# Start-up of the input projection: first weight load, sum of squares for the first norm, the slots of the early evictions and gates, and queue order of the gate-table zero fill

A Trainium2 kernel in Tile, reviewed for correctness before it was run.

## The reference

~~~python
import math
import jax, jax.numpy as jnp
from jax import lax
import numpy as np
D_MODEL = 2048
BATCH = 1
SEQ = 256
DEPTH = 1
N_META = 16
EPS = 1e-6
HEAD_DIM = 64
N_Q_HEADS = 16
N_KV_HEADS = 2
GROUP = N_Q_HEADS // N_KV_HEADS
WINDOW = 128
BLOCK = 128
Q_DIM = N_Q_HEADS * HEAD_DIM
KV_DIM = N_KV_HEADS * HEAD_DIM
LRU_WIDTH = 1024
LRU_BLOCKS = 16
LRU_BW = LRU_WIDTH // LRU_BLOCKS
CONV_W = 4
LRU_C = 8.0
IN_DIM = Q_DIM + 2 * KV_DIM + 2 * LRU_WIDTH
MIX_DIM = Q_DIM + LRU_WIDTH
PEER_HEADS = 8
N_KEYS = 128
N_EXPERTS = N_KEYS * N_KEYS
PEER_TOPK = 16
PEER_DK = 256
PEER_DK_HALF = PEER_DK // 2
PEER_CHUNK = 128
kernel_name = "hymba_swa_rglru_peer_block"
def rmsnorm(x, g):
    xf = x.astype(jnp.float32)
    y = xf * lax.rsqrt(jnp.mean(xf * xf, axis=-1, keepdims=True) + EPS)
    return (y * g.astype(jnp.float32)).astype(x.dtype)
def sink_softmax(s, mask, sink_b):
    s = jnp.where(mask, s, -1e30)
    sink = jnp.broadcast_to(sink_b, s.shape[:-1] + (1,))
    p = jax.nn.softmax(jnp.concatenate([s, sink], axis=-1), axis=-1)
    return p[..., :-1]
def window_attention(q, k, v, sinks):
    B, T, _ = q.shape
    S = T - N_META
    nb = S // BLOCK
    scale = HEAD_DIM ** -0.5
    q = q.reshape(B, T, N_KV_HEADS, GROUP, HEAD_DIM)
    k = k.reshape(B, T, N_KV_HEADS, HEAD_DIM)
    v = v.reshape(B, T, N_KV_HEADS, HEAD_DIM)
    sink_hg = sinks.astype(jnp.float32).reshape(N_KV_HEADS, GROUP)
    qm, qr = q[:, :N_META], q[:, N_META:]
    km, kr = k[:, :N_META], k[:, N_META:]
    vm, vr = v[:, :N_META], v[:, N_META:]
    s_m = jnp.einsum('bqhgd,bkhd->bhgqk', qm, km).astype(jnp.float32) * scale
    mask_m = jnp.tril(jnp.ones((N_META, N_META), bool))
    p_m = sink_softmax(s_m, mask_m, sink_hg[None, :, :, None, None])
    o_m = jnp.einsum('bhgqk,bkhd->bqhgd', p_m.astype(v.dtype), vm).reshape(B, N_META, Q_DIM)
    qb = qr.reshape(B, nb, BLOCK, N_KV_HEADS, GROUP, HEAD_DIM)
    kp = jnp.pad(kr, ((0, 0), (BLOCK, 0), (0, 0), (0, 0))).reshape(B, nb + 1, BLOCK, N_KV_HEADS, HEAD_DIM)
    vp = jnp.pad(vr, ((0, 0), (BLOCK, 0), (0, 0), (0, 0))).reshape(B, nb + 1, BLOCK, N_KV_HEADS, HEAD_DIM)
    k_meta = jnp.broadcast_to(km[:, None], (B, nb, N_META, N_KV_HEADS, HEAD_DIM))
    v_meta = jnp.broadcast_to(vm[:, None], (B, nb, N_META, N_KV_HEADS, HEAD_DIM))
    k_all = jnp.concatenate([k_meta, kp[:, :-1], kp[:, 1:]], axis=2)
    v_all = jnp.concatenate([v_meta, vp[:, :-1], vp[:, 1:]], axis=2)
    s_r = jnp.einsum('bnqhgd,bnkhd->bnhgqk', qb, k_all).astype(jnp.float32) * scale
    q_coord = jnp.arange(BLOCK)[:, None] + BLOCK
    k_coord = jnp.arange(2 * BLOCK)[None, :]
    dist = q_coord - k_coord
    band = (dist >= 0) & (dist < WINDOW)
    valid = (jnp.arange(nb)[:, None] > 0) | (k_coord >= BLOCK)
    mask_r = jnp.concatenate([jnp.ones((nb, BLOCK, N_META), bool),
                              band[None] & valid[:, None, :]], axis=-1)
    p_r = sink_softmax(s_r, mask_r[None, :, None, None], sink_hg[None, None, :, :, None, None])
    o_r = jnp.einsum('bnhgqk,bnkhd->bnqhgd', p_r.astype(v.dtype), v_all).reshape(B, S, Q_DIM)
    return jnp.concatenate([o_m, o_r], axis=1)
def rglru_branch(xb, gate, conv_w, conv_b, w_r, b_r, w_i, b_i, lam):
    B, T, W = xb.shape
    xp = jnp.pad(xb, ((0, 0), (CONV_W - 1, 0), (0, 0)))
    xc = conv_b
    for tap in range(CONV_W):
        xc = xc + conv_w[tap] * xp[:, tap:tap + T]
    xh = xc.reshape(B, T, LRU_BLOCKS, LRU_BW)
    r = jax.nn.sigmoid(jnp.einsum('btnc,ncd->btnd', xh, w_r) + b_r).reshape(B, T, W)
    i = jax.nn.sigmoid(jnp.einsum('btnc,ncd->btnd', xh, w_i) + b_i).reshape(B, T, W)
    log_a = LRU_C * r.astype(jnp.float32) * jax.nn.log_sigmoid(lam.astype(jnp.float32))
    a = jnp.exp(log_a)
    mult = jnp.sqrt(-jnp.expm1(2.0 * log_a))
    bx = mult * (i * xc).astype(jnp.float32)
    def combine(left, right):
        a_l, b_l = left
        a_r, b_r_ = right
        return a_l * a_r, a_r * b_l + b_r_
    _, h = lax.associative_scan(combine, (a, bx), axis=1)
    return (jax.nn.gelu(gate) * h.astype(xb.dtype))
def peer(x2d, w_q, sub_keys, u_tab, v_tab):
    n_tok, D = x2d.shape
    pad = (-n_tok) % PEER_CHUNK
    xp = jnp.pad(x2d, ((0, pad), (0, 0))).reshape(-1, PEER_CHUNK, D)
    def one_block(xc):
        q = (xc @ w_q).reshape(PEER_CHUNK, PEER_HEADS, 2, PEER_DK_HALF)
        s = jnp.einsum('chpd,hpkd->chpk', q, sub_keys).astype(jnp.float32)
        top_s, top_i = lax.top_k(s, PEER_TOPK)
        cand = top_s[:, :, 0, :, None] + top_s[:, :, 1, None, :]
        best_s, best_c = lax.top_k(cand.reshape(PEER_CHUNK, PEER_HEADS, PEER_TOPK * PEER_TOPK), PEER_TOPK)
        i1 = jnp.take_along_axis(top_i[:, :, 0], best_c // PEER_TOPK, axis=-1)
        i2 = jnp.take_along_axis(top_i[:, :, 1], best_c % PEER_TOPK, axis=-1)
        experts = i1 * N_KEYS + i2
        g = jax.nn.softmax(best_s, axis=-1)
        u = u_tab[experts]
        act = jax.nn.gelu(jnp.einsum('chkd,cd->chk', u, xc))
        v = v_tab[experts]
        return jnp.einsum('chk,chkd->cd', (g * act.astype(jnp.float32)).astype(v.dtype), v)
    out = lax.map(one_block, xp)
    return out.reshape(-1, D)[:n_tok]
def setup_inputs(seed: int = 0) -> dict:
    key = jax.random.key(seed)
    ks = jax.random.split(key, 24)
    f32 = jnp.float32
    def nrm(k, shape, scale):
        return jax.random.normal(k, shape, f32) * scale
    def gain(k, shape):
        return 1.0 + 0.02 * jax.random.normal(k, shape, f32)
    u_a = jax.random.uniform(ks[10], (DEPTH, LRU_WIDTH), f32, 0.9, 0.999)
    sig_l = u_a ** (1.0 / LRU_C)
    lru_lambda = jnp.log(sig_l) - jnp.log1p(-sig_l)
    return {
        "x": jax.random.normal(ks[0], (BATCH, SEQ, D_MODEL), f32),
        "meta_tokens": nrm(ks[1], (N_META, D_MODEL), 1.0),
        "norm_mix_g": gain(ks[2], (DEPTH, D_MODEL)),
        "w_in": nrm(ks[3], (DEPTH, D_MODEL, IN_DIM), D_MODEL ** -0.5),
        "b_in": nrm(ks[4], (DEPTH, IN_DIM), 0.02),
        "sinks": nrm(ks[5], (DEPTH, N_Q_HEADS), 0.5),
        "conv_w": nrm(ks[6], (DEPTH, CONV_W, LRU_WIDTH), CONV_W ** -0.5),
        "conv_b": nrm(ks[7], (DEPTH, LRU_WIDTH), 0.02),
        "w_r": nrm(ks[8], (DEPTH, LRU_BLOCKS, LRU_BW, LRU_BW), LRU_BW ** -0.5),
        "b_r": nrm(ks[9], (DEPTH, LRU_BLOCKS, LRU_BW), 0.02),
        "w_i": nrm(ks[11], (DEPTH, LRU_BLOCKS, LRU_BW, LRU_BW), LRU_BW ** -0.5),
        "b_i": nrm(ks[12], (DEPTH, LRU_BLOCKS, LRU_BW), 0.02),
        "lru_lambda": lru_lambda,
        "gn_attn_g": gain(ks[13], (DEPTH, Q_DIM)),
        "gn_lru_g": gain(ks[14], (DEPTH, LRU_WIDTH)),
        "w_out": nrm(ks[15], (DEPTH, MIX_DIM, D_MODEL), MIX_DIM ** -0.5),
        "norm_ffn_g": gain(ks[16], (DEPTH, D_MODEL)),
        "peer_wq": nrm(ks[17], (DEPTH, D_MODEL, PEER_HEADS * PEER_DK), D_MODEL ** -0.5),
        "peer_sub_keys": nrm(ks[18], (DEPTH, PEER_HEADS, 2, N_KEYS, PEER_DK_HALF), PEER_DK_HALF ** -0.5),
        "peer_u": nrm(ks[19], (DEPTH, N_EXPERTS, D_MODEL), D_MODEL ** -0.5),
        "peer_v": nrm(ks[20], (DEPTH, N_EXPERTS, D_MODEL), 0.5),
        "final_norm_g": gain(ks[21], (D_MODEL,)),
    }
def reference(x, meta_tokens, norm_mix_g, w_in, b_in, sinks, conv_w, conv_b, w_r, b_r, w_i, b_i,
              lru_lambda, gn_attn_g, gn_lru_g, w_out, norm_ffn_g, peer_wq, peer_sub_keys,
              peer_u, peer_v, final_norm_g):
    B = x.shape[0]
    meta = jnp.broadcast_to(meta_tokens[None].astype(x.dtype), (B, N_META, D_MODEL))
    h = jnp.concatenate([meta, x], axis=1)
    T = h.shape[1]
    split_at = [Q_DIM, Q_DIM + KV_DIM, Q_DIM + 2 * KV_DIM, Q_DIM + 2 * KV_DIM + LRU_WIDTH]
    for l in range(DEPTH):
        hn = rmsnorm(h, norm_mix_g[l])
        proj = hn @ w_in[l] + b_in[l]
        q, k, v, xb, gate = jnp.split(proj, split_at, axis=-1)
        o_attn = window_attention(q, k, v, sinks[l])
        o_lru = rglru_branch(xb, gate, conv_w[l], conv_b[l], w_r[l], b_r[l], w_i[l], b_i[l],
                             lru_lambda[l])
        mixed = jnp.concatenate([rmsnorm(o_attn, gn_attn_g[l]), rmsnorm(o_lru, gn_lru_g[l])], axis=-1)
        h = h + mixed @ w_out[l]
        hn = rmsnorm(h, norm_ffn_g[l]).reshape(B * T, D_MODEL)
        h = h + peer(hn, peer_wq[l], peer_sub_keys[l], peer_u[l], peer_v[l]).reshape(B, T, D_MODEL)
    y = rmsnorm(h, final_norm_g)
    return y[:, N_META:]
_drawn_inputs = setup_inputs
def setup_inputs(seed=0):
    import zlib
    import numpy as np
    out = dict(_drawn_inputs(seed))
    spreads = {}
    factors = {'sinks': 7.096, 'b_r': 5.897, 'b_i': 4.55, 'final_norm_g': 2.764}
    for name, (base, spread) in spreads.items():
        noise = np.random.default_rng([zlib.crc32(name.encode()), seed]).standard_normal(out[name].shape)
        drawn = base * np.exp(spread * noise) if base else spread * noise
        out[name] = __import__('jax').numpy.asarray(drawn.astype(out[name].dtype))
    for name, factor in factors.items():
        out[name] = (out[name] * factor).astype(out[name].dtype)
    return out
~~~

## The kernel before

This version passed the check below.

Parts that the change does not touch are left out, as marked.

~~~python
from contextlib import ExitStack
import concourse.bass as bass
import concourse.tile as tile
from concourse import mybir
from concourse.masks import make_identity
from concourse._compat import with_exitstack
from concourse.ap import dram_disjoint_views
F32 = mybir.dt.float32
F32R = mybir.dt.float32r
BF16 = mybir.dt.bfloat16
I32 = mybir.dt.int32
U32 = mybir.dt.uint32
AF = mybir.ActivationFunctionType
ALU = mybir.AluOpType
AX = mybir.AxisListType
PSUM = bass.MemoryType.PSUM
DRAM = bass.MemoryType.DRAM
D = 2048
KD = 16
NM = 16
S = 256
T = NM + S
EPS = 1e-6
NEG = -1e30
LOW = -3.0e38
NKEY = 128
NH = 8
TOPK = 16
DATA = mybir.DependencyInfo(mybir.DependencyClass.Sync, mybir.DependencyReason.DATA)
G1, G2, CW, CB, BR, BI, LAM, GNR, GNA, BIN = 0, 16, 32, 64, 72, 80, 88, 96, 104, 112
NPAR = 138
XB, KB_, VB, QB, GB = 0, 8, 9, 10, 18
NBS = [16, 8, 5, 4, 3, 2, 2, 2]
OFFS = [0, 16, 24, 29, 33, 36, 38, 40]
NCAND = 50
NEXP = NKEY * NKEY
ROW = 4 * 128
NLEAD2 = 2
NLIST = NKEY - NLEAD2
S0, M0, DO, BO, S1, M1 = range(6)
HALVES = ((0,), (0,), (0, 1), (0, 1), (1,), (1,))
CAPS = (17, 13, 13, 34, 17, 13)
BASES = (0, 17, 30, 43, 77, 94)
ONCE = (S0, DO, S1)
NT = 107
AHEAD = 5
LOOK = 2
NLEAD = 3
NS1 = 1
SQ = 28
GM = 41
RB = 3
PUMP = 1200.0
@with_exitstack
def trunk_kernel(ctx, tc, hT_d, par_d, sink_d, fg_d, win_d, wr_d, wi_d, wout_d, wq_d, sk_d, u_d, v_d, out_d):
    nc = tc.nc
    V, SC, PE, GP = nc.vector, nc.scalar, nc.tensor, nc.gpsimd
    cst = ctx.enter_context(tc.tile_pool(name="cst", bufs=1))
    st = ctx.enter_context(tc.tile_pool(name="st", bufs=5))
    dr = ctx.enter_context(tc.tile_pool(name="dr", bufs=1, space=DRAM))
    h2_d = dr.tile([128, KD, S], F32, name="h2_d")
    wg_d = nc.dram_tensor("wg_d", (NEXP + 1, ROW), F32, kind="Internal").ap()
    act_v, *gate_v = dram_disjoint_views(wg_d, 3)
    ps_x = ExitStack()
    ps = ps_x.enter_context(tc.tile_pool(name="ps", bufs=4, space=PSUM))
    par = cst.tile([128, NPAR], F32, name="par")
    ident = cst.tile([128, 128], F32, name="ident")
    iota = cst.tile([128, 128], F32, name="iota")
    ones = cst.tile([128, 128], F32, name="ones")
    epsc = cst.tile([128, 1], F32, name="epsc")
    c8 = cst.tile([128, 8], F32, name="c8")
    rs2c = cst.tile([128, 2], F32, name="rs2c")
    sinks = cst.tile([128, 16], F32, name="sinks")
    prow = cst.tile([128, 1], F32, name="prow")
    def pcol(base, i):
        return par[:, base + i:base + i + 1]
    def bcast(ap, shape):
        return ap.to_broadcast(shape)
    items = []
    later = {}
    box = {}
    def add(src, fn):
        items.append((src, fn))
        return len(items) - 1
    def at(slot, fn):
        later.setdefault(slot, []).append(fn)
    def load(src):
        raw = st.tile([128, 1024], F32, tag="raw", name="raw", bufs=RB)
        box["ld"] = nc.sync.dma_start(raw, src)
        return raw
    def split(raw):
        out = []
        for i in range(2):
            r = raw[:, 512 * i:512 * i + 512]
            hi = st.tile([128, 512], F32R, tag="hi", name="hi")
            box["hi"] = SC.activation(hi, r, AF.Copy)
            lo = st.tile([128, 512], F32R, tag="lo", name="lo")
            box["lo"] = V.tensor_tensor(lo, r, hi.bitcast(F32), ALU.subtract)
            out.append((hi, lo))
        return out
    def mm_half(acc, parts, xh, xl, k0, first, last):
        for k in range(8):
            hi, lo = parts[k // 4]
            c = slice(128 * (k % 4), 128 * (k % 4) + 128)
            PE.matmul(acc, hi[:, c], xh[:, k0 + k, :], start=first and k == 0, stop=False)
            PE.matmul(acc, hi[:, c], xl[:, k0 + k, :], start=False, stop=False)
            PE.matmul(acc, lo[:, c], xh[:, k0 + k, :], start=False, stop=last and k == 7)
    def mm_pair(acc, parts, x, k0, first, last):
        for k in range(8):
            hi, lo = parts[k // 4]
            c = slice(128 * (k % 4), 128 * (k % 4) + 128)
            PE.matmul(acc, hi[:, c], x[:, k0 + k].rearrange("p h t -> p (h t)"), start=first and k == 0, stop=False)
            PE.matmul(acc[:, S:], lo[:, c], x[:, k0 + k, 0, :], start=False, stop=last and k == 7)
    def acc_tile():
        return ps.tile([128, 512], F32, tag="acc", name="acc", bufs=4)
    def aux_tile():
        return ps.tile([128, 512], F32, tag="aux", name="aux", bufs=4)
# ... lines 118 to 139 left out
    def rstd_row(ssq, n, width, dst, pool):
        p = aux_tile()
        PE.matmul(p[:, :n], ones, ssq, start=True, stop=True)
        sd = pool.tile([128, T], F32, tag="sd", name="sd", bufs=1)
# ... lines 144 to 146 left out
    f2 = f2x.enter_context(tc.tile_pool(name="f2", bufs=1))
    f1 = f1x.enter_context(tc.tile_pool(name="f1", bufs=1))
    f0 = f0x.enter_context(tc.tile_pool(name="f0", bufs=1))
    hT = f2.tile([128, KD, T], F32, tag="t3", name="hT")
    xgh = f0.tile([128, KD, T], F32R, name="xgh")
    xgl = f0.tile([128, KD, T], F32R, name="xgl")
    rstd1 = f0.tile([128, T], F32, name="rstd1")
    rstd2 = f2.tile([128, S], F32, name="rstd2")
    ss2 = f2.tile([128, S], F32, name="ss2")
    ssA = f1.tile([128, S], F32, name="ssA")
    ssL = f1.tile([128, S], F32, name="ssL")
    rsA = f1.tile([128, S], F32, name="rsA")
    rsL = f1.tile([128, S], F32, name="rsL")
    masks = f1.tile([128, T], F32, name="masks")
    mask0 = f1.tile([128, NM + 128], F32, name="mask0")
    bd = f1.tile([128, 2, 8, 128], F32, tag="mah", name="bd")
    zt = f1.tile([128, 128], F32, name="zt")
    kT = f1.tile([128, T], F32, name="kT")
    vT = f1.tile([128, T], F32, name="vT")
    vz = f1.tile([128, 2, 2, 128], F32, name="vz")
    vm = f1.tile([2 * NM, 128], F32, name="vm")
    vmask = f1.tile([2 * NM, 128], F32, name="vmask")
    xp = f1.tile([128, 2, T + 3], F32, name="xp")
    mLh = f1.tile([128, 8, S], F32R, name="mLh")
    mLl = f1.tile([128, 8, S], F32R, name="mLl")
    mAl = f1.tile([128, 8, S], F32R, name="mAl")
    t1 = f2.tile([128, 2, 8, T], F32, tag="t1", name="lru1")
    t2 = f2.tile([128, 2, 8, T], F32, tag="t2", name="lru2")
    tA, tC = t1[:, 0], t1[:, 1]
    tR, tI = t2[:, 0], t2[:, 1]
    raw0 = {}
    seen = set()
    def start_up():
        GP.memset(epsc, EPS)
        warm = f1.tile([128, 1], F32, name="warm")
        SC.activation(warm, epsc, AF.Copy)
        nc.sync.dma_start(par, par_d)
        nc.scalar.dma_start(hT[:, 0:2, :], hT_d[:, 0:2, :])
        raw0[0] = load(items[0][0])
        nc.scalar.dma_start(hT[:, 2:4, :], hT_d[:, 2:4, :])
        nc.sync.dma_start(hT[:, 4:8, :], hT_d[:, 4:8, :])
        raw0[1] = load(items[1][0])
        nc.sync.dma_start(hT[:, 8:12, :], hT_d[:, 8:12, :])
        nc.sync.dma_start(hT[:, 12:16, :], hT_d[:, 12:16, :])
    def xg(k):
        SC.activation(xgh[:, k, :], hT[:, k, :], AF.Copy, scale=pcol(G1, k))
        V.scalar_tensor_tensor(xgl[:, k, :], hT[:, k, :], pcol(G1, k), xgh[:, k, :].bitcast(F32), ALU.mult, ALU.subtract)
    def consts():
# ... lines 195 to 197 left out
        GP.iota(prow, pattern=[[0, 1]], base=0, channel_multiplier=1, allow_small_or_imprecise_dtypes=True)
        GP.memset(zt, 0.0)
        GP.dma_start(sinks, bass.AP(tensor=sink_d.tensor, offset=sink_d.offset, ap=[[0, 128], [1, 16]]))
        GP.memset(xp, 0.0)
# ... lines 202 to 210 left out
        GP.affine_select(out=vmask[:, 64:], in_=vmask[:, 64:], pattern=[[0, 64]],
                         compare_op=ALU.is_ge, fill=0.0, base=-NM, channel_multiplier=1)
        GP.memset(masks, 0.0)
        GP.affine_select(out=masks[:, NM:NM + 128], in_=masks[:, NM:NM + 128], pattern=[[1, 128]],
                         compare_op=ALU.is_ge, fill=NEG, base=-1, channel_multiplier=-1)
        GP.affine_select(out=masks[:, NM + 128:], in_=masks[:, NM + 128:], pattern=[[-1, 128]],
                         compare_op=ALU.is_ge, fill=NEG, base=0, channel_multiplier=1)
        GP.memset(mask0[:, :NM], 0.0)
        GP.tensor_copy(mask0[:, NM:], masks[:, NM + 128:])
    sm = [f1.tile([128, T], F32, tag=f"sm{i}", name=f"sm{i}") for i in range(2)]
    def norm1(k):
        sqa = f1.tile([128, 4, T], F32, tag="oA" if k % 8 == 0 else "oL", name="sqa")
        with tc.issue_after(box["hi"].ins):
            SC.activation(sqa, hT[:, k:k + 4, :], AF.Square)
        d = sm[0] if k == 0 else sm[1]
        with tc.issue_after(box["lo"].ins):
            V.tensor_reduce(out=d, in_=sqa.rearrange("p k t -> p t k"), axis=AX.X, op=ALU.add)
            if k:
                V.tensor_tensor(sm[0], sm[0], sm[1], ALU.add)
        if k == 12:
            rstd_row(sm[0], T, D, rstd1, f1)
    def decay():
        with tc.issue_after(box["lo"].ins), tc.issue_after(box["hi"].ins):
            decay_()
    def decay_():
        sp = [f1.tile([128, 8], F32, name=f"sp{i}") for i in range(4)]
        lam = par[:, LAM:LAM + 8]
        V.tensor_scalar(sp[0], lam, -1.0, 0.0, ALU.mult, ALU.max)
        V.scalar_tensor_tensor(sp[1], lam, -1.0, lam, ALU.mult, ALU.max)
        SC.activation(sp[1], sp[1], AF.Exp, scale=-1.0)
        V.tensor_scalar(sp[2], sp[1], 2.0, None, ALU.add)
# ... lines 242 to 249 left out
        V.scalar_tensor_tensor(sp[3], sp[3], 2.0, sp[0], ALU.mult, ALU.add)
        V.tensor_scalar(c8, sp[3], -8.0, None, ALU.mult)
    def evict(acc, b, lo_t, dst, func=AF.Identity):
        n = T - lo_t
        tm = f0.tile([128, T], F32, tag="evt", name="evt", bufs=2)
        V.tensor_tensor(tm[:, :n], acc, rstd1[:, lo_t:], ALU.mult)
        SC.activation(dst, tm[:, :n], func, bias=pcol(BIN, b))
    def xb_post(b):
        def post(acc):
            if b == 0:
                at(NS1 + 1, lambda: conv(acc, b))
            else:
                conv(acc, b)
        return post
    def conv(acc, b):
        x = xp[:, b % 2, :]
        evict(acc, XB + b, 0, x[:, 3:])
        c = tC[:, b, :]
        V.tensor_scalar(c, x[:, 0:T], pcol(CW, b), pcol(CB, b), ALU.mult, ALU.add)
        for tap in range(1, 4):
            V.scalar_tensor_tensor(c, x[:, tap:tap + T], pcol(CW, tap * 8 + b), c, ALU.mult, ALU.add)
    def lru_gates(b):
        for i, (dst, bb) in enumerate(((tR, BR), (tI, BI))):
            p = aux_tile()
# ... lines 274 to 276 left out
    def lru_decay(b):
        with tc.issue_after(box["sig"].ins):
            SC.activation(tA[:, b, :], tR[:, b, :], AF.Exp, scale=c8[:, b:b + 1])
            box["tanh"] = SC.activation(tR[:, b, :], tR[:, b, :], AF.Tanh, scale=c8[:, b:b + 1])
        SC.activation(tI[:, b, :], tA[:, b, :], AF.Square)
        V.scalar_tensor_tensor(tR[:, b, :], tI[:, b, :], 1.0, tR[:, b, :], ALU.add, ALU.mult)
    def lru_mult(b):
        with tc.issue_after(box.get("exp", box["tanh"]).ins):
            box["sqrt"] = SC.activation(tR[:, b:b + 2, :], tR[:, b:b + 2, :], AF.Sqrt, scale=-1.0)
    def lru_scan(b):
        V.tensor_tensor(tC[:, b, :], tC[:, b, :], tR[:, b, :], ALU.mult)
        V.tensor_tensor_scan(tR[:, b, :], tA[:, b, :], tC[:, b, :], 0.0, ALU.mult, ALU.add)
    def zero_gates(i):
        if i == 0:
            nc.sync.dma_start(wg_d[0:1, :].rearrange("o (p n) -> (o p) n", n=128), zt[0:4, :])
            for c in range(NLIST, NKEY):
                for a in (0, 384):
                    nc.sync.dma_start(wg_d[1 + 128 * c:129 + 128 * c, a:a + 128], zt)
        rows = wg_d[1 + 512 * i:513 + 512 * i, 128:384].rearrange("(p r) (a n) -> p r a n", p=128, a=2)
        for r in range(4):
            nc.sync.dma_start(rows[:, r], bcast(zt[:, None, :], [128, 2, 128]))
    CH = [(0, NM), (NM, 128), (NM + 128, 128)]
    def v_rows():
        p = aux_tile()
        v2 = f1.tile([128, 2, NM], F32, name="v2")
        V.tensor_copy(v2, bcast(vT[:, None, 0:NM], [128, 2, NM]))
        PE.transpose(p[:2 * NM, :128], v2.rearrange("p e k -> p (e k)"), ident)
        V.tensor_tensor(vm, p[:2 * NM, :128], vmask, ALU.mult)
        for c in range(2):
            o, n = CH[c + 1]
# ... lines 307 to 314 left out
    def q_post(j):
        def post(acc):
            qTs[j] = f1.tile([128, S], F32, tag="q", name="q", bufs=3)
            evict(acc, QB + j, NM, qTs[j])
        return post
    def scores(j, tb):
        nk = NM + 128 * (tb + 1)
        mk = masks if tb else mask0
        q = qTs[j]
        s = f1.tile([128, 2, T + 1], F32, tag="s", name="s", bufs=3)
        nm = f1.tile([128, 4], F32, tag="nm", name="nm", bufs=3)
# ... lines 326 to 330 left out
        GP.tensor_copy(s[:, :, nk:nk + 1], sinks[:, 2 * j:2 * j + 2].rearrange("p (e o) -> p e o", o=1))
        V.tensor_reduce(out=nm[:, 0:2], in_=s[:, :, :nk + 1], axis=AX.X, op=ALU.max, negate=True)
        with tc.issue_after(box.get("sqrt", box["sig"]).ins):
            for e in range(2):
                box["exp"] = SC.activation(s[:, e, :nk + 1], s[:, e, :nk + 1], AF.Exp, bias=nm[:, e:e + 1], accum_out=nm[:, 2 + e:3 + e])
# ... lines 336 to 338 left out
        sm2 = f1.tile([128, 2, NM], F32, tag="sm2", name="sm2", bufs=3)
        GP.tensor_copy(sm2, s[:, :, 0:NM])
        sTs[j, tb] = (s, sm2)
    def turn(j, tb):
        s, sm2 = sTs.pop((j, tb))
        out = []
        for e in range(2):
# ... lines 346 to 350 left out
            pT = f1.tile([128, 3, 128], F32, tag="pT", name="pT", bufs=4)
# ... lines 352 to 366 left out
    def power(o, ss):
# ... lines 368 to 370 left out
        else:
            sq = f1.tile([128, S], F32, tag="sq", name="sq", bufs=2)
# ... lines 373 to 378 left out
    def gate_post(b):
        def post(acc):
            g = f1.tile([128, S], F32, tag="g", name="g", bufs=4)
            V.tensor_tensor(g, acc, rstd1[:, NM:], ALU.mult)
            at(max(box["i"], GM + b), lambda: gate_mix(b, g))
        return post
    def gate_mix(b, g):
        with tc.issue_after(box["exp"].ins):
            SC.activation(g, g, AF.Gelu_apprx_tanh, bias=pcol(BIN, GB + b))
        V.tensor_tensor(g, g, tR[:, b, NM:], ALU.mult)
        power(g, ssL)
        SC.activation(mLh[:, b, :], g, AF.Copy, scale=pcol(GNR, b))
        V.scalar_tensor_tensor(mLl[:, b, :], g, pcol(GNR, b), mLh[:, b, :].bitcast(F32), ALU.mult, ALU.subtract)
    xg_src = lambda: (xgh, xgl)
    xt_src = lambda: (xgh[:, :, NM:], xgl[:, :, NM:])
    for b in range(8):
        s_ = add_block(win_d[XB + b], xg_src, T, xb_post(b))
        at(s_ + 2, lambda b=b: lru_gates(b))
    s_ = add_block(win_d[KB_], xg_src, T, lambda acc: evict(acc, KB_, 0, kT))
    s_ = add_block(win_d[VB], xg_src, T, lambda acc: evict(acc, VB, 0, vT))
    at(s_ + 1, v_rows)
    at(7, decay)
    for k in range(4):
        at(NS1 + k // 2, lambda k=k: norm1(4 * k))
    def open_mAh():
        box["oA"] = f1.tile([128, 8, S], F32, tag="oA", name="oA")
        box["mAh"] = f1.tile([128, 8, S], F32R, tag="mah", name="mAh")
    for i in range(32):
        at(20 + i, lambda i=i: zero_gates(i))
    at(18, open_mAh)
    for b in range(8):
        at(18 + b, lambda b=b: lru_decay(b))
        at(SQ + 1 + b, lambda b=b: lru_scan(b))
    for b in range(0, 8, 2):
        at(SQ, lambda b=b: lru_mult(b))
    for j in range(8):
        s_ = add_block(win_d[QB + j], xt_src, S, q_post(j))
        for tb in range(2):
            at(s_ + 1 + tb, lambda j=j, tb=tb: scores(j, tb))
            at(s_ + 3 + tb, lambda j=j, tb=tb: turn(j, tb))
            at(s_ + 4 + tb, lambda j=j, tb=tb: weigh(j, tb))
    at(s_ + 7, lambda: rstd_row(ssA, S, 1024, rsA, f1))
    for j in range(8):
        at(s_ + 8 + j, lambda j=j: mixed(box["oA"], j, GNA, rsA, box["mAh"], mAl))
    for b in range(8):
        s_ = add_block(win_d[GB + b], xt_src, S, gate_post(b))
    accs = {}
    def out_first(n):
        def fn(parts):
            if n == 0:
                f0x.close()
                box["f3x"] = ExitStack()
                box["f3"] = box["f3x"].enter_context(tc.tile_pool(name="f3", bufs=2))
                box["xr"] = [f2.tile([128, KD, S], F32R, tag=t, name=f"xr{t}") for t in ("t1", "t2")]
# ... lines 433 to 438 left out
    def out_second(n):
        def fn(parts):
            acc = acc_tile()[:, :S]
            xrh, xrl = box["xr"]
            h2T = box["h2T"]
            mm_half(acc, parts, mLh, mLl, 0, True, True)
            hl = box["f3"].tile([128, S], F32, tag="hl", name="hl")
            V.tensor_tensor(hl, acc, rsL, ALU.mult)
            V.tensor_tensor(h2T[:, n, :], h2T[:, n, :], hl, ALU.add)
            SC.activation(xrh[:, n, :], h2T[:, n, :], AF.Copy, scale=pcol(G2, n))
# ... lines 449 to 451 left out
            else:
                sq = box["f3"].tile([128, S], F32, tag="sq2", name="sq2")
# ... lines 454 to 457 left out
        return fn
    at(s_ + 2, lambda: rstd_row(ssL, S, 1024, rsL, f1))
    for n in range(NLEAD):
        add(wout_d[n, 1], out_first(n))
# ... lines 462 to 466 left out
    def open_wq():
# ... lines 468 to 470 left out
        xpool = box["xpool"] = xx.enter_context(tc.tile_pool(name="xpool", bufs=1, side="right"))
        box["x"] = xpool.tile([128, KD, 2, S], F32R, tag="xc", name="xc")
        xpool.tile([128, 24], F32, name="xpad")
        idp = xx.enter_context(tc.tile_pool(name="idp", bufs=1, side="right"))
        idp.tile([128, 24], F32, name="ipad")
        box["ix"] = idp.tile([128, 2, 128], I32, name="gix")
        box["gw"] = idp.tile([128, 2, 128], F32, name="gw")
        box["id"] = idp.tile([128, 2, S], BF16, name="idT")
        box["iw"] = idp.tile([128, NT], I32, name="iw")
        box["iv"] = idp.tile([128, NT], I32, name="iv")
        box["ovf"] = idp.tile([128, NKEY], F32, name="ovf")
        box["nov"] = idp.tile([128, 1], I32, name="nov")
        rx = box["rx"] = ExitStack()
        rp = box["rp"] = rx.enter_context(tc.tile_pool(name="rp", bufs=1, side="right"))
        box["s"] = rp.tile([128, 2, 16, NKEY], F32, name="s_sb")
        box["top"] = rp.tile([128, 2, 16, 16], F32, name="top")
        box["tix"] = rp.tile([128, 2, 16, 16], U32, name="tix")
        box["f4x"] = ExitStack()
        f4 = box["f4"] = box["f4x"].enter_context(tc.tile_pool(name="f4", bufs=2))
        box["sk"] = f4.tile([128, 16, NKEY], F32, name="skT", bufs=1)
        GP.dma_start(box["sk"], sk_d)
    def norm2():
        rstd_row(ss2, S, D, rstd2, box["f4"])
        p = aux_tile()
        for tb in range(2):
# ... lines 496 to 498 left out
    def xnorm(k):
        tm = box["f4"].tile([128, S], F32, tag="xn", name="xn")
        xh, xl = box["x"][:, :, 0, :], box["x"][:, :, 1, :]
        with tc.issue_after(box["lo"].ins):
            V.scalar_tensor_tensor(tm, box["h2T"][:, k, :], pcol(G2, k), rstd2, ALU.mult, ALU.mult)
        SC.activation(xh[:, k, :], tm, AF.Copy)
        V.tensor_tensor(xl[:, k, :], tm, xh[:, k, :].bitcast(F32), ALU.subtract)
    def top_scores(tb, hp):
        s = box["s"][:, tb, hp, :]
        for r in range(2):
            m = box["top"][:, tb, hp, 8 * r:8 * r + 8]
            V.max(out=m, in_=s)
            V.max_index(out=box["tix"][:, tb, hp, 8 * r:8 * r + 8], in_max=m, in_values=s)
            if r == 0:
# ... lines 513 to 521 left out
    def wq_post(hp):
        def post(acc):
            q = box["f4"].tile([128, S], F32, tag="q", name="q")
            SC.activation(q, acc, AF.Copy)
            box["q", hp] = q
        return post
    box["tops"] = []
    def do_top():
        if box["tops"]:
            with tc.issue_after(box["lo"].ins):
                top_scores(*box["tops"].pop(0))
    xr_src = lambda: box["xr"]
    wq0 = len(items)
    at(wq0 - 1, open_wq)
    at(wq0, norm2)
    for hp in range(16):
        s_ = add_block(wq_d[hp], xr_src, S, wq_post(hp))
        at(s_ + 1, lambda hp=hp: key_scores(hp))
        at(s_ - 1, lambda hp=hp: xnorm(hp))
        at(s_, do_top)
    state = {"budget": 0.0}
    def routing():
        rp, top, tix, idT = box["rp"], box["top"], box["tix"], box["id"]
        ixf = rp.tile([128, 16, 16], F32, name="ixf")
        cand = rp.tile([128, NH, NCAND], F32, name="cand")
        ecan = rp.tile([128, NH, NCAND], F32, name="ecan")
        best = rp.tile([128, NH, 16], F32, name="best")
        pos = rp.tile([128, NH, 16], U32, name="pos")
        posf = rp.tile([128, NH, 16], F32, name="posf")
        es = rp.tile([128, NH, 16], F32, name="es")
        ei = rp.tile([128, NH, 16], I32, name="ei")
        e1 = rp.tile([128, NH, 16], I32, name="e1")
        zs = rp.tile([128, NH], F32, name="zs")
        eq = rp.tile([128, 16, NCAND], F32, name="eq")
        box["tops"].sort(key=lambda t: t[0])
        for tb in range(2):
            while box["tops"] and box["tops"][0][0] == tb:
# ... lines 559 to 564 left out
            for src, dst in ((top[:, tb], cand), (ixf, ecan)):
                sv = src.rearrange("p (h q) k -> p h q k", q=2)
                a_, b_ = sv[:, :, 0, :], sv[:, :, 1, :]
                for a in range(8):
                    nb = NBS[a]
                    V.tensor_tensor(dst[:, :, OFFS[a]:OFFS[a] + nb], b_[:, :, 0:nb],
                                    bcast(a_[:, :, a:a + 1], [128, NH, nb]), ALU.add)
                V.tensor_tensor(dst[:, :, 42:50], a_[:, :, 8:16], bcast(b_[:, :, 0:1], [128, NH, 8]), ALU.add)
                yield 1000
            for h in range(NH):
                c = cand[:, h, :]
                for r in range(2):
                    m = best[:, h, 8 * r:8 * r + 8]
                    V.max(out=m, in_=c)
                    V.max_index(out=pos[:, h, 8 * r:8 * r + 8], in_max=m, in_values=c)
                    if r == 0:
# ... lines 581 to 583 left out
            for h in range(NH):
                V.tensor_tensor(eq, bcast(iota[:, None, 0:NCAND], [128, 16, NCAND]),
                                bcast(posf[:, h, :, None], [128, 16, NCAND]), ALU.is_equal)
                yield 900
                V.tensor_tensor(eq, eq, bcast(ecan[:, h, None, :], [128, 16, NCAND]), ALU.mult)
                yield 900
                V.tensor_reduce(out=es[:, h, :], in_=eq, axis=AX.X, op=ALU.add)
                yield 900
            V.tensor_copy(zs, best[:, :, 0])
            V.tensor_tensor(best, best, bcast(zs[:, :, None], [128, NH, 16]), ALU.subtract)
            SC.activation(best, best, AF.Exp, scale=rs2c[:, tb:tb + 1])
            V.tensor_scalar(posf, es, 1.0, float(ROW), ALU.add, ALU.mult)
            V.tensor_scalar(box["ix"][:, tb], posf.rearrange("p h k -> p (h k)"), prow, float(128 * (tb + 1)), ALU.add, ALU.add)
            yield 500
            V.tensor_reduce(out=zs, in_=best, axis=AX.X, op=ALU.add)
            V.reciprocal(zs, zs)
            V.tensor_tensor(box["gw"][:, tb].rearrange("p (h k) -> p h k", k=16), best, bcast(zs[:, :, None], [128, NH, 16]), ALU.mult)
            scatter(tb)
            yield 600
# ... lines 603 to 613 left out
    def scatter(tb):
        flat = gate_v[tb].rearrange("e c -> (e c)").rearrange("(n o) -> n o", o=1)
        before = []
        for h in range(NH):
            mine = []
            for k in range(16):
                j = 16 * h + k
                d = GP.indirect_dma_start(out=flat, out_offset=bass.IndirectOffsetOnAxis(ap=box["ix"][:, tb, j:j + 1], axis=0),
                                          in_=box["gw"][:, tb, j:j + 1], in_offset=None, compute_op=ALU.add).ins
                tc.add_to_no_dep_group(f"g{tb}{h}", d)
                if k:
                    tc.declare_no_dep(d, group=f"g{tb}{h}", reason="the experts of one head of a token differ")
                else:
                    for b in before:
                        tc.add_manual_dep(d, b.name, DATA, reason="adds of another head may meet")
                mine.append(d)
            before = mine
    def lists():
# ... lines 632 to 634 left out
        for t in range(0, S, 4):
            oh = lp.tile([128, 4, 2, 128], BF16, tag="oh", name="oh", bufs=2)
            V.tensor_tensor(oh, bcast(iob[:, None, None, :], [128, 4, 2, 128]),
                            bcast(idT[:, :, t:t + 4].rearrange("p i t -> p t i")[:, :, :, None], [128, 4, 2, 128]), ALU.is_equal)
            for j in range(4):
                PE.matmul(cnt[:, t // 128, :], oh[:, j, 1, :], oh[:, j, 0, :], start=(t + j) % 128 == 0, stop=(t + j) % 128 == 127)
            yield 1300
        F = lp.tile([128, 2, 128], F32, name="F", bufs=1)
        cl = lp.tile([128, 6, 128], BF16, name="cl", bufs=1)
        tot = lp.tile([128, 6, 128], F32, name="tot", bufs=1)
        cum = lp.tile([128, 6, 128], F32, name="cum", bufs=1)
        one = tot[:, 0:2]
        V.tensor_scalar(F, cnt, 0.5, None, ALU.is_gt)
        V.tensor_scalar(one, cnt, 1.0, None, ALU.is_equal)
        V.memset(F[:, :, NLIST:], 0.0)
        V.memset(one[:, :, NLIST:], 0.0)
        V.tensor_tensor(cl[:, BO], F[:, 0], F[:, 1], ALU.mult)
        yield 1500
# ... lines 653 to 672 left out
        many = lp.tile([128, 3], F32, name="many", bufs=1)
# ... lines 674 to 692 left out
        yield 2500
        V.tensor_reduce(out=ovf, in_=fits.rearrange("p k c -> p c k"), axis=AX.X, op=ALU.add)
        V.tensor_reduce(out=many[:, 0:1], in_=ovf, axis=AX.X, op=ALU.add)
        pn = aux_tile()
        PE.matmul(pn[:, 0:1], ones, many[:, 0:1], start=True, stop=True)
        V.tensor_copy(box["nov"], pn[:, 0:1])
        V.tensor_reduce(out=F[:, 0], in_=cum.rearrange("p k c -> p c k"), axis=AX.X, op=ALU.add)
        V.tensor_scalar(F[:, 0], F[:, 0], -1.0, None, ALU.add)
        yield 2500
        si = lp.tile([128, 2, 128], I32, name="si", bufs=1)
        sb = lp.tile([128, 2, 128], BF16, name="sb", bufs=1)
# ... lines 704 to 709 left out
        for g in range(0, NKEY, 4):
            ea = lp.tile([128, 4, 128], BF16, tag="ea", name="ea", bufs=2)
            eb = lp.tile([128, 4, NT], BF16, tag="eb", name="eb", bufs=2)
            ew = lp.tile([128, 4, 2, NT], BF16, tag="oh", name="ew", bufs=2)
            V.tensor_tensor(ea, bcast(iob[:, None, :], [128, 4, 128]), bcast(sb[:, 0, g:g + 4, None], [128, 4, 128]), ALU.is_equal)
            V.tensor_tensor(eb, bcast(iob[:, None, 0:NT], [128, 4, NT]), bcast(sb[:, 1, g:g + 4, None], [128, 4, NT]), ALU.is_equal)
            for j in range(4):
                SC.activation(ew[:, j, 0, :], eb[:, j, :], AF.Copy, scale=float(g + j))
            SC.activation(ew[:, :, 1, :], eb, AF.Copy, scale=box["row1"])
            for j in range(4):
                PE.matmul(pl, ea[:, j], ew[:, j], start=g + j == 0, stop=g + j == NKEY - 1)
            yield 1300
        lf = lp.tile([128, 2, NT], F32, name="lf", bufs=1)
        V.tensor_copy(lf, pl)
        V.scalar_tensor_tensor(lf[:, 0], lf[:, 0], 128.0, lf[:, 1], ALU.mult, ALU.add)
        V.tensor_copy(box["iw"], lf[:, 0])
        V.tensor_scalar(lf[:, 1], lf[:, 0], -1.0, 0.0, ALU.add, ALU.max)
        V.tensor_copy(box["iv"], lf[:, 1])
        yield 1200
    def pump(ns):
        with tc.issue_after(box["lo"].ins):
            state["budget"] = min(state["budget"] + ns, 1500.0)
            while state["budget"] > 0:
# ... lines 733 to 736 left out
    def open_a():
# ... lines 738 to 740 left out
        box["hp"] = box["wax"].enter_context(tc.tile_pool(name="hp", bufs=3))
        box["pb"] = box["wax"].enter_context(tc.tile_pool(name="pb", bufs=3))
        box["lx"] = ExitStack()
        lp = box["lp"] = box["lx"].enter_context(tc.tile_pool(name="lp", bufs=2))
        iob = box["iob"] = lp.tile([128, 128], BF16, name="iob", bufs=1)
        tri = box["tri"] = lp.tile([128, 128], BF16, name="tri", bufs=1)
        onb = box["onb"] = lp.tile([128, 128], BF16, name="onb", bufs=1)
        row1 = box["row1"] = lp.tile([128, 1], F32, name="row1", bufs=1)
# ... lines 749 to 753 left out
    def a_post(c):
        def post(acc):
            half = box["hp"].tile([128, S], F32, tag="hs", name="hs")
            SC.activation(half, acc[:, S:], AF.Copy)
            V.tensor_tensor(half, acc[:, :S], half, ALU.add)
            a = box["hp"].tile([128, 2, 128], F32, tag="at", name="at")
            SC.activation(a.rearrange("p b t -> p (b t)"), half, AF.Gelu_apprx_tanh)
            if c < NLIST:
                nc.scalar.dma_start(act_v[1 + 128 * c:129 + 128 * c, :].rearrange("p (a t) -> p a t", t=128)[:, 0::3, :], a)
            else:
                box["act", c - NLIST] = a
        return post
    x_src = lambda: box["x"]
    a0 = len(items)
    at(a0, open_a)
    for c in range(NKEY):
        s_ = add_pair(u_d[c], x_src, a_post(c))
        at(s_ - 1, lambda: pump(PUMP))
        at(s_, lambda: pump(PUMP))
    def close_a():
        ps_x.close()
        box["bx"] = ExitStack()
        pob = box["bx"].enter_context(tc.tile_pool(name="pob", bufs=1, space=PSUM, reuse_waits="tile"))
        box["o"] = [[pob.tile([128, 512], F32, name=f"oacc{tb}_{q}") for q in range(4)] for tb in range(2)]
        fin = box["xpool"].tile([128, 12, 512], F32, tag="xc", name="fin")
# ... lines 779 to 781 left out
    for k in range(6):
        n_ = CAPS[k] - (3 if k == M1 else 0)
        spread += [((j + 0.5) / n_, k, BASES[k] + j) for j in range(n_)]
    order = [(BO, None)] * NLEAD2 + [(k, T_) for _, k, T_ in sorted(spread)] + tail
# ... lines 786 to 790 left out
    def gather_v(i):
        raw = box["raw", i] = box["pb"].tile([128, D], F32, tag="vr", name="vr", bufs=5)
        T_ = order[i][1]
        if T_ is None:
            c = NLIST + i
            nc.sync.dma_start(raw, v_d[128 * c:128 * c + 128, :])
            return
        GP.indirect_dma_start(out=raw, out_offset=None, in_=v_d, in_offset=bass.IndirectOffsetOnAxis(ap=box["iv"][:, T_:T_ + 1], axis=0))
    def gather_w(i):
        wg = box["wg", i] = box["pb"].tile([128, ROW], F32, tag="wg", name="wg", bufs=5)
        k, T_ = order[i]
        if T_ is None:
            c = NLIST + i
            nc.sync.dma_start(wg[:, :256], wg_d[1 + 128 * c:129 + 128 * c, 128:384])
            return
        GP.indirect_dma_start(out=wg if k in (DO, BO) else wg[:, :256], out_offset=None, in_=wg_d,
                              in_offset=bass.IndirectOffsetOnAxis(ap=box["iw"][:, T_:T_ + 1], axis=0),
                              element_offset=256 if k in (S1, M1) else 0)
    def split_w(wg, k, scale=None, act=None):
        pb = box["pb"]
        w = pb.tile([128, 2, 128], F32, tag="w", name="w", bufs=2)
        wh = pb.tile([128, 2, 128], F32R, tag="wh", name="wh", bufs=4)
# ... lines 813 to 815 left out
        if k in (DO, BO):
            V.tensor_tensor(w, a4[:, 0::3, :] if act is None else act, a4[:, 1:3, :] if act is None else a4[:, 0:2, :], ALU.mult)
        else:
            V.tensor_tensor(w[:, tb, :], a4[:, 0, :], a4[:, 1, :], ALU.mult)
        if k == DO:
            fac = pb.tile([128, 2], F32, tag="fac2", name="fac2", bufs=4)
# ... lines 822 to 825 left out
        if k in (S0, S1):
            fac = pb.tile([128, 1], F32, tag="fac", name="fac", bufs=4)
# ... lines 828 to 832 left out
        wl = pb.tile([128, 2, 128], F32R, tag="wl", name="wl", bufs=4)
# ... lines 834 to 836 left out
    def split_v(raw, facs=(None,)):
        parts = []
        for fac, h in [(f, h) for f in facs for h in range(2)]:
            r = raw[:, 1024 * h:1024 * h + 1024]
            hi = box["pv"].tile([128, 1024], F32R, tag="vh", name="vh", bufs=8)
            lo = box["pv"].tile([128, 1024], F32R, tag="vl", name="vl", bufs=8)
            if fac is None:
                SC.activation(hi, r, AF.Copy)
                V.tensor_tensor(lo, r, hi.bitcast(F32), ALU.subtract)
            else:
                SC.activation(hi, r, AF.Copy, scale=fac)
# ... lines 848 to 860 left out
    def leftovers():
        n = nc.values_load(box["nov"][0:1, 0:1], min_val=0, max_val=NEXP)
        with tc.If(n > 0):
            with tc.For_i(0, NLIST, 1) as c:
                pb = box["pb"]
                raw = pb.tile([128, D], F32, tag="vr", name="vr", bufs=5)
                wg = pb.tile([128, ROW], F32, tag="wg", name="wg", bufs=5)
# ... lines 868 to 872 left out
    def residual(k):
        hr = box["hr", k] = box["pb"].tile([128, S], F32, tag="hr", name="hr", bufs=2)
# ... lines 875 to 882 left out
    def stats(tb):
        zz = box["zz", tb] = box["pb"].tile([128, 8], F32, tag="zz", name="zz", bufs=2)
# ... lines 885 to 900 left out
    def open_pv():
# ... lines 902 to 906 left out
        box["pv"] = box["vx"].enter_context(tc.tile_pool(name="pv", bufs=1, side="right"))
# ... lines 908 to 927 left out
    def b_stage():
        close_a()
        n = len(order)
        for i, (k, _) in enumerate(order):
# ... lines 932 to 944 left out
            if i == last_at[0]:
                warm = box["pb"].tile([128, 1], F32, name="warm", bufs=1)
# ... lines 947 to 1015 left out
def kernel(**inputs):
# ... lines 1017 to 1021 left out
    aps = [nc.dram_tensor(k, a.shape, mybir.dt.from_np(a.dtype), kind="ExternalInput").ap() for k, a in arrays.items()]
    out = nc.dram_tensor("out", (S, D), F32, kind="ExternalOutput").ap()
# ... lines 1024 to 1028 left out
~~~

## The change

The change shortens the start and takes work off the Vector engine. The first weight tile arrives as two half loads so that its split can begin sooner, and the sum of squares for `rstd1` is accumulated on GpSimd instead of by Vector reductions. Since that sum is ready later, `rstd_row` and the first convolutions move to slot `NS1 + 4`, and the LRU gates are spread out behind them. The zero fill of the gate table is queued behind the latest weight load so that it does not delay the weight stream.

~~~diff
--- before.py
+++ after.py
@@ -181,9 +181,11 @@
         warm = f1.tile([128, 1], F32, name="warm")
         SC.activation(warm, epsc, AF.Copy)
         nc.sync.dma_start(par, par_d)
         nc.scalar.dma_start(hT[:, 0:2, :], hT_d[:, 0:2, :])
-        raw0[0] = load(items[0][0])
+        raw0[0] = st.tile([128, 1024], F32, tag="raw", name="raw", bufs=RB)
+        for i in range(2):
+            nc.sync.dma_start(raw0[0][:, 512 * i:512 * i + 512], items[0][0][:, 512 * i:512 * i + 512])
         nc.scalar.dma_start(hT[:, 2:4, :], hT_d[:, 2:4, :])
         nc.sync.dma_start(hT[:, 4:8, :], hT_d[:, 4:8, :])
         raw0[1] = load(items[1][0])
         nc.sync.dma_start(hT[:, 8:12, :], hT_d[:, 8:12, :])
@@ -216,20 +218,18 @@
         GP.affine_select(out=masks[:, NM + 128:], in_=masks[:, NM + 128:], pattern=[[-1, 128]],
                          compare_op=ALU.is_ge, fill=NEG, base=0, channel_multiplier=1)
         GP.memset(mask0[:, :NM], 0.0)
         GP.tensor_copy(mask0[:, NM:], masks[:, NM + 128:])
-    sm = [f1.tile([128, T], F32, tag=f"sm{i}", name=f"sm{i}") for i in range(2)]
+    sm = [f1.tile([128, T], F32, name="sm0")]
     def norm1(k):
         sqa = f1.tile([128, 4, T], F32, tag="oA" if k % 8 == 0 else "oL", name="sqa")
         with tc.issue_after(box["hi"].ins):
             SC.activation(sqa, hT[:, k:k + 4, :], AF.Square)
-        d = sm[0] if k == 0 else sm[1]
-        with tc.issue_after(box["lo"].ins):
-            V.tensor_reduce(out=d, in_=sqa.rearrange("p k t -> p t k"), axis=AX.X, op=ALU.add)
-            if k:
-                V.tensor_tensor(sm[0], sm[0], sm[1], ALU.add)
-        if k == 12:
-            rstd_row(sm[0], T, D, rstd1, f1)
+        for j in range(4):
+            if k or j:
+                GP.tensor_tensor(sm[0], sm[0], sqa[:, j, :], ALU.add)
+            else:
+                GP.tensor_copy(sm[0], sqa[:, j, :])
     def decay():
         with tc.issue_after(box["lo"].ins), tc.issue_after(box["hi"].ins):
             decay_()
     def decay_():
@@ -255,10 +255,10 @@
         V.tensor_tensor(tm[:, :n], acc, rstd1[:, lo_t:], ALU.mult)
         SC.activation(dst, tm[:, :n], func, bias=pcol(BIN, b))
     def xb_post(b):
         def post(acc):
-            if b == 0:
-                at(NS1 + 1, lambda: conv(acc, b))
+            if b < 2:
+                at(NS1 + 4, lambda: conv(acc, b))
             else:
                 conv(acc, b)
         return post
     def conv(acc, b):
@@ -286,16 +286,17 @@
     def lru_scan(b):
         V.tensor_tensor(tC[:, b, :], tC[:, b, :], tR[:, b, :], ALU.mult)
         V.tensor_tensor_scan(tR[:, b, :], tA[:, b, :], tC[:, b, :], 0.0, ALU.mult, ALU.add)
     def zero_gates(i):
-        if i == 0:
-            nc.sync.dma_start(wg_d[0:1, :].rearrange("o (p n) -> (o p) n", n=128), zt[0:4, :])
-            for c in range(NLIST, NKEY):
-                for a in (0, 384):
-                    nc.sync.dma_start(wg_d[1 + 128 * c:129 + 128 * c, a:a + 128], zt)
-        rows = wg_d[1 + 512 * i:513 + 512 * i, 128:384].rearrange("(p r) (a n) -> p r a n", p=128, a=2)
-        for r in range(4):
-            nc.sync.dma_start(rows[:, r], bcast(zt[:, None, :], [128, 2, 128]))
+        with tc.issue_after(box["ld"].ins):
+            if i == 0:
+                nc.sync.dma_start(wg_d[0:1, :].rearrange("o (p n) -> (o p) n", n=128), zt[0:4, :])
+                for c in range(NLIST, NKEY):
+                    for a in (0, 384):
+                        nc.sync.dma_start(wg_d[1 + 128 * c:129 + 128 * c, a:a + 128], zt)
+            rows = wg_d[1 + 512 * i:513 + 512 * i, 128:384].rearrange("(p r) (a n) -> p r a n", p=128, a=2)
+            for r in range(4):
+                nc.sync.dma_start(rows[:, r], bcast(zt[:, None, :], [128, 2, 128]))
     CH = [(0, NM), (NM, 128), (NM + 128, 128)]
     def v_rows():
         p = aux_tile()
         v2 = f1.tile([128, 2, NM], F32, name="v2")
@@ -392,15 +393,16 @@
     xg_src = lambda: (xgh, xgl)
     xt_src = lambda: (xgh[:, :, NM:], xgl[:, :, NM:])
     for b in range(8):
         s_ = add_block(win_d[XB + b], xg_src, T, xb_post(b))
-        at(s_ + 2, lambda b=b: lru_gates(b))
+        at(max(s_ + 2, NS1 + 5 + b), lambda b=b: lru_gates(b))
     s_ = add_block(win_d[KB_], xg_src, T, lambda acc: evict(acc, KB_, 0, kT))
     s_ = add_block(win_d[VB], xg_src, T, lambda acc: evict(acc, VB, 0, vT))
     at(s_ + 1, v_rows)
     at(7, decay)
     for k in range(4):
         at(NS1 + k // 2, lambda k=k: norm1(4 * k))
+    at(NS1 + 4, lambda: rstd_row(sm[0], T, D, rstd1, f1))
     def open_mAh():
         box["oA"] = f1.tile([128, 8, S], F32, tag="oA", name="oA")
         box["mAh"] = f1.tile([128, 8, S], F32R, tag="mah", name="mAh")
     for i in range(32):
~~~

## The check

The check is the build for the chip, then a run in the instruction-level simulator with its race detector on. The run must end, and the outputs must be finite and agree with the reference within bounds. The ways it can end:

A. it passes
B. a data race: two accesses to the same memory (SBUF, PSUM or DRAM) that nothing orders, a PSUM bank conflict among them
C. a semaphore race: a wait that different increments can meet, or an increment or clear that is not ordered with a wait and can change what the wait sees
D. deadlock or hang: instructions wait on each other for ever, whether the build finds the cycle, the simulator stops, or the run times out
E. NaN or inf turns up in an output or on the way
F. wrong values: finite, but they differ from the reference by more than the check allows
G. a read of memory that was never written or still holds another tile's data, or an access out of bounds
H. the build refuses the kernel: no space, an operand or instruction that the hardware rules do not allow, or a check of the builder such as low-precision accumulation
I. the chip stops the program with an error

## The review, before the run

**Slot order around `rstd1` (least trusted).** `raw` is [128, 1024] and `mm_half` covers 8 of the 16 k-tiles, so each block makes two items. Block b of XB therefore ends, and calls its post, at item 2b+1: items 1, 3 and 5 for b = 0, 1, 2.

The only writer of `rstd1` is now `at(NS1 + 4, lambda: rstd_row(sm[0], T, D, rstd1, f1))`, which is slot 5. The deferral is `if b < 2: at(NS1 + 4, ...)`. Block 2 is not deferred, so `conv(acc, 2)` is called directly inside item 5's function. Its `evict` does `V.tensor_tensor(tm[:, :n], acc, rstd1[:, lo_t:], ALU.mult)`. Whether that comes before or after `rstd_row` depends on whether a slot's callbacks run before or after the item's own function.

The driver loop is left out, but other code settles the order:
- `gate_post` runs inside an item and registers `at(max(box["i"], GM + b), ...)`. Gate b ends at item 37+2b. For b = 5, 6, 7 the maximum is 47, 49, 51, the current item itself. If callbacks ran first, those three mixes would be lost and the earlier version could not have passed.
- `at(wq0 - 1, open_wq)` prepares the next phase's pools on the slot of the last output item. That item is probably an `out_second`, which still uses `box["f3"]` and `mLh`. This too fits callbacks running after the item.

With callbacks after the item, the trace at 5 is: block 2's matmuls, `conv(acc, 2)` reading `rstd1`, then `rstd_row` writing it, then conv 0 and conv 1. Tile derives dependencies from program order, so it makes the write wait for the read and cannot repair the order. Block 2 reads a [128, 272] tile that nothing has written. Before the change, `rstd_row` ran in slot 2 and the first direct conv was at item 3, one item later. Deferring `b < 3`, or using slot 4, would be consistent.

**Order inside slot 5.** `rstd_row` is registered while the schedule is built and conv 0 and 1 during the run, so those two follow the write. Safe.

**Sum on GpSimd.** k=0, j=0 copies and the other 15 sub-tiles add, so all 16 k-tiles are summed in fp32. All operands are in SBUF, as the Trainium skill's "PSUM — Partial Sum Buffer" requires of GpSimd. The `oA`/`oL` reuse and the in-place chain on `sm0` are ordered by Tile. `norm1` runs in slots 1 and 2, before slot 5.

**PSUM.** Blocks 0 and 1 keep their `acc` until slot 5, block 2 takes the third buffer at item 4 and block 3 the fourth at item 6. Block 4 at item 8 needs one of these buffers back, and conv 0 releases one. Four buffers suffice.

**Gates.** `max(s_ + 2, NS1 + 5 + b)` gives 6, 7, 8, 9, 11 and so on, all after the matching conv. Gate 7 stays at 17, before `lru_decay` and `open_mAh` at 18.

**`xp`.** Rows alternate by `b % 2`. The whole tile is zeroed, and evictions write only from column 3, so the padding survives any conv order.

**First load.** The two halves cover columns 0–511 and 512–1023 and match the reads in `split`. `box["ld"]` is set by item 1's load and refreshed long before slot 20.

**Zero fill.** `issue_after(box["ld"].ins)` points to an earlier SP instruction. That load waits for a `raw` slot, which a split frees; the split does not depend on the fill. No cycle.

**Space.** One [128, 272] tile (`sm1`) is removed and none is added. `name="sm0"` without a tag follows `kT` and `sp`.

**How it would show.** The most natural report is a read of unwritten memory. A pass needs the hidden loop to run callbacks before the item.

Chances: A 17%, B 2%, C 1%, D 7%, E 13%, F 3%, G 48%, H 8%, I 1%.

Forecast: G

## The result

The version read memory that it had not written, or went out of bounds.

~~~text
RuntimeError: Attempt to read data for sbuf tensor rstd1_88 (id: 18) accessed memory that's uninitialized
~~~

## The repair

A later version passed the same check. Against the failing version:

~~~diff
--- before.py
+++ after.py
@@ -250,19 +250,19 @@
         V.scalar_tensor_tensor(sp[3], sp[3], 2.0, sp[0], ALU.mult, ALU.add)
         V.tensor_scalar(c8, sp[3], -8.0, None, ALU.mult)
     def evict(acc, b, lo_t, dst, func=AF.Identity):
         n = T - lo_t
         tm = f0.tile([128, T], F32, tag="evt", name="evt", bufs=2)
         V.tensor_tensor(tm[:, :n], acc, rstd1[:, lo_t:], ALU.mult)
         SC.activation(dst, tm[:, :n], func, bias=pcol(BIN, b))
     def xb_post(b):
         def post(acc):
-            if b < 2:
+            if b < 3:
                 at(NS1 + 4, lambda: conv(acc, b))
             else:
                 conv(acc, b)
         return post
     def conv(acc, b):
         x = xp[:, b % 2, :]
         evict(acc, XB + b, 0, x[:, 3:])
         c = tC[:, b, :]
         V.tensor_scalar(c, x[:, 0:T], pcol(CW, b), pcol(CB, b), ALU.mult, ALU.add)
~~~

## Why

**The fault.** The change moved the one writer of `rstd1` later than one of its readers. The writer is now `at(NS1 + 4, lambda: rstd_row(sm[0], T, D, rstd1, f1))`. `NS1` is 1, so it is traced in slot 5. Its early readers are the evictions (`gate_post` reads it too, much later): `V.tensor_tensor(tm[:, :n], acc, rstd1[:, lo_t:], ALU.mult)`.

**The count.** A `raw` tile is [128, 1024] and holds 8 of the 16 k-tiles, which is what `mm_half` consumes in one call. A block of `win_d` therefore takes two items, and XB block b ends at item 2b+1. Blocks 0, 1, 2 and 3 call their post at items 1, 3, 5 and 7.

`xb_post` defers its `conv` only under `if b < 2:`. Blocks 0 and 1 put their `conv` into slot 5, behind `rstd_row`, which was registered there while the schedule was built. Block 2 takes the `else` branch at item 5 and calls `conv(acc, b)` at once.

An item's function comes before the callbacks of its slot. The trace at 5 is therefore block 2's matmuls, `conv(acc, 2)` reading `rstd1`, then `rstd_row` writing it, then `conv` of blocks 0 and 1. Tile builds its dependencies from the order in which the code issues accesses. It can make the later write wait for the earlier read, but it cannot turn that read into a consumer of the later write. Block 2's multiplication reads a tile that nothing has filled, and the simulator stops with "sbuf tensor rstd1_88 ... accessed memory that's uninitialized".

**Why the earlier version passed.** There `norm1(12)` sat in slot `NS1 + 1` = 2 and ended with `rstd_row`. Block 0 was deferred to slot 2, behind it. The first direct `conv` was block 1 at item 3, one item after the write. The change moved the write by three slots, and the threshold from one deferred block to two. Three blocks finish by item 5.

**The repair.** One line changes, `if b < 2:` to `if b < 3:`. Block 2 now also registers its `conv` in slot 5, behind `rstd_row`. The first direct `conv` is block 3 at item 7. The write precedes every read in code order, so Tile orders each read behind it. This cures the fault: no memset or dummy fill was added to satisfy the checker.

The repair also supports the slot order. Block 2 registers for slot 5 during item 5 itself. Had that slot's callbacks already run, its `conv` would have been lost and the check would hardly have passed.

**What has no part in it.** The repair leaves untouched the two half loads of `raw0[0]`, the GpSimd sum into `sm[0]`, the new gate slots and `issue_after(box["ld"].ins)` around the zero fill. All of them passed with it. The GpSimd sum concerns the fault only in that `rstd_row` was moved along with it.

**What is not settled.** The message names the tile but neither the block nor the instruction. `add_block` and the driver loop are among the lines left out, so the item count rests on the tile shapes and the order on the code around them. Moving `rstd_row` and the two deferred convolutions to slot 4 would also put the write first by this count (not run).

## On a chip

Yes, by the code: nothing on a chip would order `rstd_row` before block 2's multiplication, so that multiplication would use whatever bytes lay in `rstd1`. The 128 channels of block 2 would be scaled wrongly, and through `ssL` and `rsL` the error would reach all LRU channels. No chip run is shown, and whether the result would stay finite is open.

## The review in hindsight

The forecast was right, in cause and in letter. The deciding step was to number the items on which blocks 0, 1 and 2 end (1, 3 and 5) and set them against slot 5, where `rstd_row` now sits. That left block 2 as the only direct `conv` not behind the write.

The order inside a slot was not visible, and the review derived it from `at(max(box["i"], GM + b), ...)`, which, with `box["i"]` the current item, works for the last gate blocks only if callbacks follow the item, and from the slot of `open_wq`. One small slip there: gate block 4 ends at item 45 and `GM + 4` is 45, so it belongs in the list with 5, 6 and 7. The conclusion does not change. The first remedy named, deferring `b < 3`, is the repair that passed.

## What to carry to other kernels

When a producer is moved to a later step of a hand-written schedule, number the step of every consumer and check that each comes after it in code order. A threshold such as `b < 2` has to be recomputed from those numbers, including the consumer that falls on the producer's own step. Where one step runs both an item and its callbacks, settle which comes first. Tile keeps the order in which the code issues a read and a write of the same bytes, and does not move a read behind a write that is issued later.
